# A change to a kernel

A Trainium2 kernel in Tile for eight cores. Each change is traced through the code before it is run; then its result is given, and at the end why.

## The inputs

From the reference program:

~~~python
D_MODEL = 1024
BATCH = 1
SEQ = 256
DEPTH = 2
HEAD_DIM = 64
NSA_HEADS = 12
NSA_KV_HEADS = 4
NSA_GROUP = NSA_HEADS // NSA_KV_HEADS
NSA_WIDTH = NSA_HEADS * HEAD_DIM
NSA_KV_WIDTH = NSA_KV_HEADS * HEAD_DIM
N_BRANCH = 3
CMP_LEN = 32
CMP_STRIDE = 16
CMP_HIDDEN = 4 * HEAD_DIM
SEL_BLOCK = 64
SEL_TOP = 16
WINDOW = 512
Q_BLOCK = 128
GMLP_CHUNK = 128
GMLP_GROUPS = 12
GMLP_WIDTH = 3 * D_MODEL // 4
GMLP_GROUP_DIM = GMLP_WIDTH // GMLP_GROUPS
MEM_LEN = 256
MEM_HEADS = 4
MEM_WIDTH = MEM_HEADS * HEAD_DIM
D_FF = -(-8 * D_MODEL // (3 * 256)) * 256
ROPE_THETA = 10000.0
NORM_EPS = 1e-6
NEG_INF = -1e30
FORCE_BONUS = 1e4
NSA_IN = NSA_WIDTH + 6 * NSA_KV_WIDTH + N_BRANCH * NSA_HEADS + MEM_WIDTH
GMLP_IN = 2 * GMLP_WIDTH + MEM_WIDTH
kernel_name = 'hybrid_gmlp_nsa_interleaved'
_first_inputs = setup_float32
~~~

## The kernel

This version passes the check below. Parts that the changes do not touch are left out, as marked.

~~~python
import numpy as np
import ml_dtypes
import concourse.bass as bass
from concourse import mybir
BF = mybir.dt.bfloat16
F32 = mybir.dt.float32
A = mybir.AluOpType
ACT = mybir.ActivationFunctionType
AX = mybir.AxisListType.X
G8 = [list(range(8))]
ALL = ("core_a", "core_b", "hbm")
EPS = 1e-6
def input_shard_spec():
    return {
        "ffn_w_gate": (None, None, ALL),
        "ffn_w_up": (None, None, ALL),
        "ffn_w_down": (None, None, ALL),
        "gmlp_w_out": (None, None, ALL),
        "nsa_w_out": (None, None, ALL),
    }
def _tables():
    bf = ml_dtypes.bfloat16
    t = {}
    t["ident"] = np.eye(128, dtype=np.float32).astype(bf)
    t["identf"] = np.eye(128, dtype=np.float32)
    s = np.arange(128)
    t["tril"] = (0.5 * (s[:, None] <= s[None, :])).astype(np.float32).astype(bf)
# ... lines 28 to 34 stand in the diff
    t["maskc"] = np.concatenate([mc, np.zeros((256, 1), np.float32)], 1).reshape(2, 128, 16).astype(bf)
    t["valid"] = okc.any(-1).astype(np.float32).reshape(2, 128, 1)
    half = 32
    inv = (10000.0 ** (-np.arange(half, dtype=np.float32) / half)).astype(np.float32)
    ang = tok[:, None].astype(np.float32) * inv[None, :]
    co, si = np.cos(ang), np.sin(ang)
    cs = np.concatenate([co, co, -si, si], 1).astype(np.float32)
    t["cs"] = cs.reshape(2, 128, 128)
    return t
def kernel(tc, ins, outs):
    nc = tc.nc
    out = outs[0]
    with (
        tc.sbuf_pool(name="sb", bufs=1) as sb,
        tc.tile_pool(name="pp", bufs=7, space=bass.MemoryType.PSUM) as pp,
        tc.tile_pool(name="pw", bufs=1, space=bass.MemoryType.PSUM) as pw,
        nc.allow_non_contiguous_dma("weight slices"),
    ):
        with tc.manual_schedule():
            _body(tc, nc, ins, out, sb, pp, pw)
def _body(tc, nc, ins, out, sb, pp, pw):
    F = {"svA": 1, "E1": 256, "E2": 256, "E2s": 2, "E4": 256, "E4s": 2, "E5": 256, "E6": 256, "E6s": 2, "y": 256, "ys": 2}
    F.update({f"a{l}{t}": 256 for l in range(2) for t in range(3)})
    bufs = {n: sb.tile([96 if n in ("a02", "a12") else 128, 8, f], F32 if f < 256 else BF, name="ex_" + n)
            for n, f in F.items()}
    with tc.collective(replica_groups=G8, shared_outs=[b[:] for b in bufs.values()], sems=len(bufs)) as cc:
# ... lines 61 to 65 left out
        _run(tc, nc, ins, out, sb, pp, pw, bufs, send, recv)
def _run(tc, nc, ins, out, sb, pp, pw, bufs, send, recv):
    tab = {k: nc.inline_tensor(v, name="tb_" + k) for k, v in _tables().items()}
    SYNC = mybir.DependencyInfo(mybir.DependencyClass.Sync, mybir.DependencyReason.DATA)
    def T(name, shape, dt=BF, tag=None):
        return sb.tile(shape, dt, name=name, **({"tag": tag} if tag else {}))
    def ps(name, dt=F32, shape=None):
        if shape is None:
            shape = [128, 512] if dt == F32 else [128, 1024]
        return pp.tile(shape, dt, name=name, tag="ps")
    def after(i, gate):
        tc.add_manual_dep(i.ins, gate.ins.name, SYNC, reason="order")
        return i
    def dma(dst, src, gate=None, eng=None):
        i = (eng or nc.sync).dma_start(out=dst, in_=src)
        if gate is not None:
            after(i, gate)
        return i
    def mm(o, l, r, start, stop):
        return nc.tensor.matmul(o, lhsT=l, rhs=r, start=start, stop=stop)
    kp = lambda ap: ap.rearrange("(k p) n -> p k n", p=128)
    def bc(ap, n):
        return ap.unsqueeze(2).to_broadcast([ap.shape[0], ap.shape[1], n])
    wsrc = T("wsrc", [128, 128])
    nc.vector.memset(wsrc[:], 0.5)
    pdum = pw.tile([128, 512], F32, name="pdum")
    def warm(n):
        for _ in range(n):
            mm(pdum[:].rearrange("p (a n) -> p a n", a=4), wsrc[:], wsrc[:].unsqueeze(1).to_broadcast([128, 4, 128]), True, True)
    x, mem = ins["x"], ins["mem"]
# ... lines 96 to 102 stand in the diff
    dma(nmix[:], rows("norm_mix"), eng=nc.scalar)
    dma(ident[:], tab["ident"][:, :], eng=nc.scalar)
    nc.scalar.preload_act_table(ACT.Gelu_apprx_tanh)
    pid = nc.partition_id()
    c = pid // 4
    j = pid % 4
    xn = T("xn", [128, 1024])
    dma(xn[:], x[0, bass.ds(c * 128, 128), :])
    wv_t = T("wv_t", [128, 8, 256])
    dma(wv_t[:], kp(wi[0])[:, :, bass.ds(j * 192 + 768, 256)])
# ... lines 113 to 121 stand in the diff
    load_kvm(0, 0)
    load_kvm(0, 1)
    wu_t = T("wu_t", [128, 8, 256])
    dma(wu_t[:], kp(wi[0])[:, :, bass.ds(j * 192, 256)])
    def load_wout(name, w, gate=None):
        t = T(name, [128, 4, 256])
        dma(t[0:96], w[0, 0:768].rearrange("(j p h) n -> p j (h n)", j=4, h=2), gate)
        dma(t[96:128], w[0, 768:1024].rearrange("(j p h) n -> p j (h n)", j=4, h=2), gate)
        return t
    def load_ffn_up(l, gates):
        g = T(f"wg{l}", [128, 8, 352], tag="wg")
        u = T(f"wup{l}", [128, 8, 352], tag="wup")
        dma(g[:], kp(ins["ffn_w_gate"][l]), gates[0])
        for h in range(2):
            dma(u[:, 4 * h:4 * h + 4], kp(ins["ffn_w_up"][l])[:, 4 * h:4 * h + 4], gates[1 + h])
        return g, u
    def load_ffn_down(l, gate=None):
        a = T(f"wda{l}", [128, 8, 256], tag="wda")
        b = T(f"wdb{l}", [96, 8, 128], tag="wdb")
        v = ins["ffn_w_down"][l].rearrange("(r q) n -> r q n", r=8)
        dma(a[:], v[:, 0:256, :].rearrange("r (p h) n -> p r (h n)", h=2), gate)
# ... lines 143 to 170 stand in the diff
    for k in range(8):
        o = (k % 5) * 128
        nc.tensor.transpose(pxt[k // 5][:, o:o + 128], xn[:, k * 128:(k + 1) * 128], ident[:])
    for a, b in ((0, 3), (3, 5)):
        nc.vector.tensor_tensor(xTs[0][:, a:b, :], pxt[0][:, a * 128:b * 128].rearrange("p (k n) -> p k n", k=b - a),
# ... lines 176 to 182 stand in the diff
        for k in range(8):
            q, i = slot(k)
            o = i * 256 + t * 128
            nc.tensor.transpose(pmt[q][:, o:o + 128], memn_[:, t, k * 128:(k + 1) * 128], ident[:])
    mem_transposes(pmt, 0)
    pv = ps("pv")
    for k in range(8):
        mm(pv[:, 0:192], xT(k), wv_t[:, k, 0:192], k == 0, k == 7)
# ... lines 191 to 197 stand in the diff
    dma(ws[:], ins["gmlp_w_s"][0, bass.ds(j * 3, 3)].rearrange("g t s -> t g s"), sv_i)
    tril = T("tril", [128, 128])
    dma(tril[:], tab["tril"][:, :], sv_i)
    xr = T("xr", [128, 2, 128])
# ... lines 202 to 215 stand in the diff
            q, i = slot(k)
            src = pmt[q][:, i * 256:(i + 1) * 256]
            g = vT[:, 16 + 8 * l + k:17 + 8 * l + k]
            if k >= n:
                nc.scalar.activation(memT[q][:, i, :], src, ACT.Copy, scale=g)
            else:
                nc.vector.tensor_scalar(memT[q][:, i, :], src, g, None, op0=A.mult)
        return memT
    memT0 = mem_evac(0, pmt, 6)
# ... lines 225 to 237 stand in the diff
            off = (1280, 1792, 768, 1024, 1536, 2048)[i]
# ... lines 239 to 254 stand in the diff
            pkvm = ps(f"pkvm{l}_{t}")
# ... lines 256 to 349 stand in the diff
        for h in range(2):
            nc.tensor.transpose(pt[:, h * 128:(h + 1) * 128], mov[:, h, :], ident[:])
        warm(n_warm)
        mine = T(f"{name}_m", [128, 256])
        m_i = nc.vector.tensor_copy(mine[:], pt[:, 0:256])
        recv(name, send(name, mine[:]))
        return bufs[name], m_i
    def out_proj(po, every, wo, first):
        ev = every[:].rearrange("p (c j) (h t) -> p j h c t", c=2, h=2)
        for jj in range(4):
            for h in range(2):
                mm(po[:, 0:256], wo[:, jj, h * 128:(h + 1) * 128], ev[:, jj, h], first and jj == 0 and h == 0,
                   jj == 3 and h == 1)
    def send_x(name, xg, sq, n_warm):
        pst = ps(f"{name}_ps")
        for t in range(2):
            mm(pst[:, t:t + 1], sq[:, t * 128:(t + 1) * 128], ones_b[:], True, True)
        warm(n_warm)
        st = T(f"{name}_st", [128, 2], F32)
        st_i = nc.vector.tensor_copy(st[:], pst[:, 0:2])
        inc = send(name, xg[:])
        inc2 = send(name + "s", st[:])
        recv(name, inc)
        recv(name + "s", inc2)
        return bufs[name], st_i
# ... lines 375 to 381 stand in the diff
        rows_ = (128, 128, 96)
# ... lines 383 to 388 stand in the diff
        def gate(t):
# ... lines 390 to 402 stand in the diff
        for t in range(3):
            pg[t], pu_[t] = ps(f"pg{l}_{t}"), ps(f"pu{l}_{t}")
            if t == 0:
                pr = ps(f"prs{l}")
        product(pg[0], wg, 0)
        product(pu_[0], wu, 0, 0, 2)
        for tt in range(2):
            mm(pr[:, tt * 128:(tt + 1) * 128], rs[:, tt:tt + 1].to_broadcast([128, 128]), identf[:], True, True)
        nc.scalar.copy(rb[:], pr[:, 0:256])
        product(pu_[0], wu, 0, 2, 8)
        product(pg[1], wg, 1)
# ... lines 414 to 436 stand in the diff
    g_ffn0, g_mix1, g_ffn1 = gcol[:, 3:4], gcol[:, 0:1], gcol[:, 4:5]
    out_proj(px1, e1, wo0, False)
    x1 = T("x1", [128, 256], F32)
    xg1 = T("xg1", [128, 256])
    sq1 = T("sq1", [128, 256])
    xg1_i = nc.vector.tensor_scalar(xg1[:], px1[:, 0:256], g_ffn0, None, op0=A.mult)
    nc.scalar.activation(sq1[:], px1[:, 0:256], ACT.Square)
    nc.scalar.copy(x1[:], px1[:, 0:256])
    pmt1 = [ps(f"pmt1_{q}", BF) for q in range(3)]
    mem_transposes(pmt1, 0)
    e2, st2 = send_x("E2", xg1, sq1, 0)
    mem_transposes(pmt1, 1)
    warm(1)
    px2 = ps("px2")
    mm(px2[:, 0:256], identf[:], x1[:], True, False)
    rs2 = norms("E2")
    memT1 = mem_evac(1, pmt1, 4)
    ffd0 = load_ffn_down(0, st2)
# ... lines 455 to 473 stand in the diff
    def down_T(po, evs, t, wda, wdb):
        for r in range(8):
            l = wda[:, r, t * 128:(t + 1) * 128] if t < 2 else wdb[:, r, :]
            mm(po[:, 0:256], l, evs[t][:, r, :], False, t == 2 and r == 7)
    for t in range(3):
        down_T(px2, a0, t, *ffd0)
    x2 = T("x2", [128, 256], F32)
    xg2 = T("xg2", [128, 256])
    nc.vector.tensor_scalar(xg2[:], px2[:, 0:256], g_mix1, None, op0=A.mult)
    sq2 = T("sq2", [128, 256])
    nc.scalar.activation(sq2[:], px2[:, 0:256], ACT.Square)
# ... lines 485 to 497 stand in the diff
    dma(maskc[:], tab["maskc"][bass.ds(c, 1)].rearrange("o p n -> (o p) n"), st4)
    dma(valid[:], tab["valid"][bass.ds(c, 1)].rearrange("o p n -> (o p) n"), st4)
    dma(cmp_w1["cv"][:], kp(ins["nsa_cv_w1"][0]), st4)
    wo1 = load_wout("wo1", ins["nsa_w_out"], st4)
    ffn1 = load_ffn_up(1, [st4] * 3)
    gfin = T("gfin", [128, 128])
# ... lines 504 to 552 stand in the diff
        nc.vector.tensor_tensor(t1[:], src, co, op=A.mult)
        for h in range(2):
            o = slice(32 * h, 32 * h + 32)
            i_ = slice(32 - 32 * h, 64 - 32 * h)
            ix = (slice(None),) * (len(shape) - 1)
            nc.vector.tensor_tensor(t2[ix + (o,)], src[ix + (i_,)], si[ix + (o,)], op=A.mult)
# ... lines 559 to 565 stand in the diff
         csr[:, :, 64:128].unsqueeze(2).to_broadcast([128, 2, 2, 64]), kr[:])
# ... lines 567 to 576 stand in the diff
    for h in range(3):
# ... lines 578 to 612 stand in the diff
    hp = T("hp", [128, 2, 2, 1], F32)
    hvs = {}
    def hidden(i, n):
        hvs[i] = ps(f"phid{i}")
        for ht in range(2):
            for m in range(16):
                mm(hvs[i][:, ht * 16:ht * 16 + 16], cmp_w1[n][:, m, ht * 128:(ht + 1) * 128], kb[i][:, :, m], m == 0, m == 15)
    def hidden_sum(i):
        hv = hvs[i][:, 0:32].rearrange("p (a n) -> p a n", n=16)
        nc.vector.tensor_copy(hp[:, i], hv[:, :, 15:16])
        nc.vector.tensor_tensor(hh[:, i], hv[:, :, 0:15], hp[:, i].to_broadcast([128, 2, 15]), op=A.add)
    def hidden_tanh(i):
# ... lines 625 to 682 stand in the diff
    cd = T("cd", [128, 3, 15], F32)
# ... lines 684 to 734 stand in the diff
    warm(2)
    nc.scalar.preload_act_table(ACT.Silu)
    px3 = ps("px3")
    mm(px3[:, 0:256], identf[:], x2[:], True, False)
    e5, _ = gather_features("E5", mo1, 6)
    out_proj(px3, e5, wo1, False)
    x3 = T("x3", [128, 256], F32)
    xg3 = T("xg3", [128, 256])
    nc.vector.tensor_scalar(xg3[:], px3[:, 0:256], g_ffn1, None, op0=A.mult)
    sq3 = T("sq3", [128, 256])
    nc.scalar.activation(sq3[:], px3[:, 0:256], ACT.Square)
    nc.scalar.copy(x3[:], px3[:, 0:256])
    warm(2)
    e6, st6 = send_x("E6", xg3, sq3, 5)
    rs6 = norms("E6")
    ffd1 = load_ffn_down(1, st6)
    a1 = ffn_act(1, e6, rs6, *ffn1)
    wda, wdb = ffd1
    y = T("y", [128, 2, 128])
    sty = T("sty", [128, 2], F32)
    pos = [ps(f"px4_{tt}") for tt in range(2)]
    for tt in range(2):
        mm(pos[tt][:, 0:128], x3[:, tt * 128:(tt + 1) * 128], identf[:], True, False)
    for t in range(3):
        for tt in range(2):
            for r in range(8):
                w = wda[:, r, t * 128:(t + 1) * 128] if t < 2 else wdb[:, r, :]
# ... lines 762 to 768 stand in the diff
    recv("ys", inc2)
    rsy = norms("y")
    recv("y", inc)
    ye = bufs["y"]
    ot = T("ot", [128, 2, 8, 128])
    outv = out[0].rearrange("(t p) n -> p t n", p=128)
    for tt, a, b in ((0, 0, 2), (0, 2, 8), (1, 0, 8)):
        nc.vector.tensor_scalar(ot[:, tt, a:b, :], ye[:, a:b, tt * 128:(tt + 1) * 128], rsy[:, tt:tt + 1], None, op0=A.mult)
        nc.sync.dma_start(out=outv[:, tt, a * 128:b * 128], in_=ot[:, tt, a:b, :].rearrange("p r n -> p (r n)"))
~~~

## The check

Each version is built for the chip and then run in the instruction-level simulator with its race detector on. The run must end, and the outputs must be finite and agree with the reference within bounds. A version can fail by a data race, a semaphore race, a deadlock, NaN or inf, wrong values, a read of memory that it has not written, or a refusal by the build. The simulator fills memory that was never written with NaN and refuses most reads of bytes that still belong to an earlier tile. Tile gives a tile its slot at its first write; tiles of one tag take their slots in the order in which the code first writes them, while other ready work may be reordered; a deadlock over slots is found when the kernel is built.

## Change 1, to the kernel above

~~~diff
--- before.py
+++ after.py
@@ -28,7 +28,9 @@
     tok = np.arange(256)
     key = np.arange(256)
     m = np.where(key[None, :] <= tok[:, None], 0.0, -1e30).astype(np.float32)
-    t["mask"] = m.reshape(2, 128, 256).astype(bf)
+    m = m.reshape(2, 128, 256)
+    t["mask"] = np.stack([m, m.reshape(2, 128, 2, 128).transpose(0, 3, 2, 1).reshape(2, 128, 256)], 2).astype(bf)
+    t["half"] = (0.5 * (np.arange(192)[None, :] // 64 == np.arange(3)[:, None])).astype(np.float32).astype(bf)
     ce = np.arange(15) * 16 + 31
     okc = ce[None, :] <= tok[:, None]
     mc = np.where(okc, 0.0, -1e30).astype(np.float32)
@@ -96,7 +98,9 @@
     wi, wn, wkvm = ins["gmlp_w_in"], ins["nsa_w_in"], ins["w_mem_kv"]
     ident = T("ident", [128, 128])
     nmix = T("nmix", [16, 128])
-    vecs = T("vecs", [44, 128])
+    vecs = T("vecs", [32, 128])
+    bsr = T("bsr", [3, 128])
+    half = T("half", [3, 192])
     memn_ = T("memn_", [128, 2, 1024])
     rows = lambda n: ins[n].rearrange("l (k p) -> (l k) p", p=128)
     dma(memn_[:, 0, :], mem[0, 0:128], eng=nc.scalar)
@@ -113,9 +117,10 @@
     dma(memn_[:, 1, :], mem[0, 128:256])
     dma(vecs[0:16, :], rows("norm_mem"))
     dma(vecs[16:32, :], rows("norm_ffn"))
-    dma(vecs[32:44, :], ins["gmlp_b_s"][0])
-    wmq = [T(f"wmq{l}", [128, 8, 64]) for l in range(2)]
-    dma(wmq[0][:], kp(wi[0])[:, :, bass.ds(j * 64 + 1536, 64)])
+    dma(bsr[:], ins["gmlp_b_s"][0, bass.ds(j * 3, 3)])
+    dma(half[:], tab["half"][:, :])
+    wmq = T("wmq", [128, 8, 64])
+    dma(wmq[:], kp(wi[0])[:, :, bass.ds(j * 64 + 1536, 64)])
     wkvl = [T(f"wkvl{l}", [128, 8, 2, 64]) for l in range(2)]
     def load_kvm(l, i, gate=None):
         dma(wkvl[l][:, :, i, :], kp(wkvm[l])[:, :, bass.ds(j * 64 + 256 * i, 64)], gate)
@@ -143,28 +148,29 @@
         dma(b[:], v[:, 256:352, :].rearrange("r p n -> p r n"), gate)
         return a, b
     ones_b = T("ones_b", [128, 1])
-    nc.gpsimd.memset(ones_b[:], 1.0)
-    mhalf = T("mhalf", [128, 8], F32)
-    nc.gpsimd.memset(mhalf[:], -0.5)
+    nc.gpsimd.memset(ones_b[:], 1.0 / 1024)
+    kvn = [T(f"kvn{l}", [128, 2, 129]) for l in range(2)]
+    vo = T("vo", [128, 2, 2, 65])
+    for l in range(2):
+        nc.gpsimd.memset(kvn[l][:, :, 128:129], 1.0)
+    nc.gpsimd.memset(vo[:, :, :, 64:65], 1.0)
     junk = T("junk", [128, 1024])
     junk2 = T("junk2", [128, 1024])
-    def rsqrt(name, ss, n, scale):
-        me = T(name + "_e", [128, n], F32)
+    def rsqrt(name, ms, n):
         r = T(name, [128, n], F32)
-        nc.vector.tensor_scalar(me[:], ss, scale, EPS, op0=A.mult, op1=A.add)
-        nc.gpsimd.tensor_tensor(r[:], me[:], mhalf[:, 0:n], op=A.pow)
+        nc.gpsimd.tensor_scalar(r[:], ms, EPS, -0.5, op0=A.add, op1=A.pow)
         return r
     pvec = ps("pvec", BF)
     warm(5)
     nc.tensor.transpose(pvec[:, 0:16], nmix[:], ident[0:16, 0:16])
     warm(3)
-    vT = T("vT", [128, 60], F32)
+    vT = T("vT", [128, 48], F32)
     nc.vector.tensor_copy(vT[:, 0:16], pvec[:, 0:16])
     msm = T("msm", [128, 2], F32)
-    nc.vector.scalar_tensor_tensor(junk2[:], memn_[:, 0, :], 1.0, memn_[:, 0, :], op0=A.mult, op1=A.mult,
+    nc.vector.scalar_tensor_tensor(junk2[:], memn_[:, 0, :], 1.0 / 1024, memn_[:, 0, :], op0=A.mult, op1=A.mult,
                                    accum_out=msm[:, 0:1])
     msx = T("msx", [128, 1], F32)
-    nc.scalar.activation(junk[:], xn[:], ACT.Square, accum_out=msx[:])
+    nc.scalar.activation(junk[:], xn[:], ACT.Square, scale=1.0 / 32, accum_out=msx[:])
     xTs = [T("xTa", [128, 5, 128]), T("xTb", [128, 3, 128])]
     xT = lambda k: xTs[k // 5][:, k % 5, :]
     pxt = [ps("pxta", BF), ps("pxtb", BF)]
@@ -176,7 +182,7 @@
                                 bc(vT[:, a:b], 128), op=A.mult)
     for k in (5, 6, 7):
         nc.scalar.activation(xT(k), pxt[1][:, (k - 5) * 128:(k - 4) * 128], ACT.Copy, scale=vT[:, k:k + 1])
-    rsx = rsqrt("rsx", msx[:], 1, 1.0 / 1024)
+    rsx = rsqrt("rsx", msx[:], 1)
     pmt = [ps(f"pmt0_{q}", BF) for q in range(3)]
     slot = lambda k: (0, k) if k < 4 else (1 + (k - 4) // 2, k % 2)
     def mem_transposes(pmt, t):
@@ -191,7 +197,7 @@
     v = T("v", [128, 192], F32)
     nc.scalar.activation(v[:], pv[:, 0:192], ACT.Gelu_apprx_tanh, scale=rsx[:, 0:1])
     sv = T("sv", [128, 1], F32)
-    sv_i = nc.scalar.activation(junk[:, 0:192], v[:], ACT.Square, accum_out=sv[:])
+    sv_i = nc.scalar.activation(junk[:, 0:192], v[:], ACT.Square, scale=768 ** -0.5, accum_out=sv[:])
     gv = T("gv", [128, 192])
     dma(gv[:], ins["gmlp_v_norm"][0:1, bass.ds(j * 192, 192)].to_broadcast([128, 192]), sv_i)
     ws = T("ws", [128, 3, 128])
@@ -202,14 +208,12 @@
     dma(xr[:], x[0, :, bass.ds(pid * 128, 128)].rearrange("(t p) n -> p t n", p=128), sv_i)
     wo0 = load_wout("wo0", ins["gmlp_w_out"], sv_i)
     pvec2 = ps("pvec2", BF)
-    nc.tensor.transpose(pvec2[:, 0:44], vecs[:], ident[0:44, 0:44])
-    nc.vector.tensor_copy(vT[:, 16:60], pvec2[:, 0:44])
-    bs = T("bs", [128, 3], F32)
-    nc.vector.tensor_scalar(bs[:], vT[:, bass.ds(j * 3 + 48, 3)], 0.5, None, op0=A.mult)
+    nc.tensor.transpose(pvec2[:, 0:32], vecs[:], ident[0:32, 0:32])
+    nc.vector.tensor_copy(vT[:, 16:48], pvec2[:, 0:32])
     rsc0 = T("rsc0", [128, 1], F32)
     nc.vector.tensor_scalar(rsc0[:], rsx[:], 0.125, None, op0=A.mult)
     mem_transposes(pmt, 1)
-    nc.scalar.activation(junk[:], memn_[:, 1, :], ACT.Square, accum_out=msm[:, 1:2])
+    nc.scalar.activation(junk[:], memn_[:, 1, :], ACT.Square, scale=1.0 / 32, accum_out=msm[:, 1:2])
     def mem_evac(l, pmt, n):
         memT = [T(f"memT{l}_{q}", [128, (4, 2, 2)[q], 256], tag=f"memT{q}") for q in range(3)]
         for k in range(8):
@@ -225,13 +229,14 @@
     nc.scalar.preload_act_table(ACT.Exp)
     svA = bufs["svA"]
     inc0 = send("svA", sv[:])
-    rsm = rsqrt("rsm", msm[:], 2, 1.0 / 1024)
+    rsm = rsqrt("rsm", msm[:], 2)
     w0 = recv("svA", inc0)
     ffn0_g = T("wg0", [128, 8, 352], tag="wg")
     ffn0_u = T("wup0", [128, 8, 352], tag="wup")
     dma(ffn0_g[:], kp(ins["ffn_w_gate"][0]), w0)
     dma(ffn0_u[:, 0:4], kp(ins["ffn_w_up"][0])[:, 0:4], w0)
-    dma(wmq[1][:], kp(wn[0])[:, :, bass.ds(j * 64 + 2340, 64)], w0)
+    wq = T("wq", [128, 8, 330])
+    dma(wq[:, :, 0:64], kp(wn[0])[:, :, bass.ds(j * 64 + 2340, 64)], w0)
     wkv = T("wkv", [128, 8, 6, 64])
     def load_wkv(slots, gate):
         for i in slots:
@@ -239,16 +244,13 @@
             dma(wkv[:, :, i, :], kp(wn[0])[:, :, bass.ds(j * 64 + off, 64)], gate)
     load_wkv((1,), w0)
     kmT = [T(f"kmT{l}", [64, 256]) for l in range(2)]
-    kvn = [T(f"kvn{l}", [128, 2, 128]) for l in range(2)]
     qmT = [T(f"qmT{l}", [64, 128]) for l in range(2)]
     pmq = ps("pmq")
     for k in range(8):
-        mm(pmq[0:64, 0:128], wmq[0][:, k, :], xT(k), k == 0, k == 7)
-    nc.vector.tensor_copy(qmT[0][:], pmq[0:64, 0:128])
-    pu = ps("pu")
-    def u_product():
-        for k in range(8):
-            mm(pu[:, 0:192], xT(k), wu_t[:, k, 0:192], k == 0, k == 7)
+        mm(pmq[:, 0:64], xT(k), wmq[:, k, :], k == 0, k == 7)
+    qmr0 = T("qmr0", [128, 64])
+    nc.vector.tensor_scalar(qmr0[:], pmq[:, 0:64], rsc0[:, 0:1], None, op0=A.mult)
+    pqm0 = ps("pqm0", BF)
     warm(4)
     def mem_kv(l, memT, rsm):
         for t in range(2):
@@ -256,94 +258,92 @@
             for k in range(8):
                 mm(pkvm[:, 0:128], memT[slot(k)[0]][:, slot(k)[1], t * 128:(t + 1) * 128],
                    wkvl[l][:, k].rearrange("p i n -> p (i n)"), k == 0, k == 7)
-            nc.vector.tensor_scalar(kvn[l][:, t, :], pkvm[:, 0:128], rsm[:, t:t + 1], None, op0=A.mult)
+            nc.vector.tensor_scalar(kvn[l][:, t, 0:128], pkvm[:, 0:128], rsm[:, t:t + 1], None, op0=A.mult)
     def mem_kT(l):
         pkt = ps(f"pkmT{l}", BF)
         for t in range(2):
             nc.tensor.transpose(pkt[0:64, t * 128:(t + 1) * 128], kvn[l][:, t, 0:64], ident[:])
         nc.scalar.copy(kmT[l][:], pkt[0:64, 0:256])
+    nc.tensor.transpose(pqm0[0:64, 0:128], qmr0[:], ident[:])
+    nc.vector.tensor_copy(qmT[0][:], pqm0[0:64, 0:128])
     mem_kv(0, memT0, rsm)
+    pu = ps("pu")
+    def u_product(k0, k1):
+        for k in range(k0, k1):
+            mm(pu[:, 0:192], xT(k), wu_t[:, k, 0:192], k == 0, k == 7)
+    u_product(0, 6)
     mem_kT(0)
-    u_product()
-    pws = ps("pws", BF)
-    for g in range(3):
-        nc.tensor.transpose(pws[:, g * 128:(g + 1) * 128], ws[:, g, :], ident[:])
-    wsT = T("wsT", [128, 3, 128])
-    nc.vector.tensor_tensor(wsT[:], pws[:, 0:384].rearrange("p (g n) -> p g n", g=3),
-                            tril[:].unsqueeze(1).to_broadcast([128, 3, 128]), op=A.mult)
+    u_product(6, 8)
     vg = T("vg", [128, 192], F32)
     nc.vector.tensor_tensor(vg[:], v[:], gv[:], op=A.mult)
     sv1 = T("sv1", [128, 1], F32)
     nc.vector.tensor_reduce(sv1[:], svA[:, bass.ds(c * 4, 4), 0], axis=AX, op=A.add)
-    rsv = rsqrt("rsv", sv1[:], 1, 1.0 / 768)
+    rsv = rsqrt("rsv", sv1[:], 1)
     class MemAttention:
-        def __init__(self, l, rsc):
-            self.l, self.rsc = l, rsc
+        def __init__(self, l):
+            self.l = l
         def scores(self):
             l = self.l
             self.sc = ps(f"msc{l}")
             mm(self.sc[:, 0:256], qmT[l][:], kmT[l][:], True, True)
+            for t in range(2):
+                mm(self.sc[:, 256 + t * 128:384 + t * 128], kmT[l][:, t * 128:(t + 1) * 128], qmT[l][:], t == 0, False)
         def max(self):
-            l = self.l
-            mx = T(f"mmx{l}", [128, 1], F32)
-            nc.vector.reduce_max(mx[:], self.sc[:, 0:256], axis=AX, negate=True)
-            self.nb = T(f"mnb{l}", [128, 1], F32)
-            nc.vector.tensor_tensor(self.nb[:], mx[:], self.rsc, op=A.mult)
+            self.nm = T(f"mnm{self.l}", [128, 1])
+            nc.vector.reduce_max(self.nm[:], self.sc[:, 0:256], axis=AX, negate=True)
+        def sub(self):
+            mm(self.sc[:, 256:512].rearrange("p (t n) -> p t n", t=2), self.nm[:, 0:1].to_broadcast([128, 128]),
+               ident[:].unsqueeze(1).to_broadcast([128, 2, 128]), False, True)
         def exp(self):
-            l = self.l
-            self.p = T(f"mp{l}", [128, 256])
-            self.sm = T(f"msum{l}", [128, 1], F32)
-            nc.scalar.activation(self.p[:], self.sc[:, 0:256], ACT.Exp, bias=self.nb[:, 0:1], scale=self.rsc,
-                                 accum_out=self.sm[:])
-        def transposes(self):
-            self.pt = ps(f"mpt{self.l}", BF)
-            for t in range(2):
-                nc.tensor.transpose(self.pt[:, t * 128:(t + 1) * 128], self.p[:, t * 128:(t + 1) * 128], ident[:])
-        def copy(self):
-            l = self.l
-            self.rc = T(f"mrc{l}", [128, 1], F32)
-            nc.vector.reciprocal(self.rc[:], self.sm[:])
-            self.pT = T(f"mpT{l}", [128, 256])
-            nc.vector.tensor_copy(self.pT[:], self.pt[:, 0:256])
+            self.pT = T(f"mpT{self.l}", [128, 256])
+            nc.scalar.activation(self.pT[:], self.sc[:, 256:512], ACT.Exp)
         def values(self):
             l = self.l
             self.po = ps(f"mpo{l}")
             for t in range(2):
-                mm(self.po[:, 0:64], self.pT[:, t * 128:(t + 1) * 128], kvn[l][:, t, 64:128], t == 0, t == 1)
+                mm(self.po[:, 0:65], self.pT[:, t * 128:(t + 1) * 128], kvn[l][:, t, 64:129], t == 0, t == 1)
+        def recip(self):
+            self.rc = T(f"mrc{self.l}", [128, 1], F32)
+            nc.vector.reciprocal(self.rc[:], self.po[:, 64:65])
         def out(self, mo):
             nc.scalar.activation(mo[:, 192:256], self.po[:, 0:64], ACT.Copy, scale=self.rc[:, 0:1])
-    ma0 = MemAttention(0, rsc0[:, 0:1])
+    ma0 = MemAttention(0)
     ma0.scores()
+    pws = ps("pws", BF)
+    for g in range(3):
+        nc.tensor.transpose(pws[:, g * 128:(g + 1) * 128], ws[:, g, :], ident[:])
     z = T("z", [128, 192], F32)
     z2 = T("z2", [128, 192], F32)
     nc.vector.tensor_scalar(z[:], pu[:, 0:192], rsx[:, 0:1], None, op0=A.mult)
     nc.scalar.activation(z2[:], z[:], ACT.Square)
     ma0.max()
+    ma0.sub()
+    px1 = ps("px1")
+    for t in range(2):
+        mm(px1[:, t * 128:(t + 1) * 128], xr[:, t, :], ident[:], t == 0, False)
     nc.vector.scalar_tensor_tensor(z2[:], z2[:], 1.0 / 0.044715, z[:], op0=A.add, op1=A.mult)
-    ma0.exp()
     tu = T("tu", [128, 192], F32)
     nc.scalar.activation(tu[:], z2[:], ACT.Tanh, scale=0.044715 * 0.7978845608028654)
     vn = T("vn", [128, 192])
     nc.vector.tensor_scalar(vn[:], vg[:], rsv[:, 0:1], None, op0=A.mult)
-    warm(4)
-    ma0.transposes()
+    wsT = T("wsT", [128, 3, 128])
+    nc.vector.tensor_tensor(wsT[:], pws[:, 0:384].rearrange("p (g n) -> p g n", g=3),
+                            tril[:].unsqueeze(1).to_broadcast([128, 3, 128]), op=A.mult)
+    ma0.exp()
     pmx = ps("pmx")
+    mm(pmx[:, 0:192], bsr[:], half[:], True, False)
+    warm(2)
     for g in range(3):
-        mm(pmx[:, g * 64:(g + 1) * 64], wsT[:, g, :], vn[:, g * 64:(g + 1) * 64], True, True)
-    ma0.copy()
+        mm(pmx[:, g * 64:(g + 1) * 64], wsT[:, g, :], vn[:, g * 64:(g + 1) * 64], False, g == 2)
     ma0.values()
     warm(3)
     u = T("u", [128, 192], F32)
     nc.vector.scalar_tensor_tensor(u[:], tu[:], 1.0, z[:], op0=A.add, op1=A.mult)
     mo0 = T("mo0", [128, 256])
+    ma0.recip()
     ma0.out(mo0)
     nc.scalar.preload_act_table(ACT.Silu)
-    for g in range(3):
-        s = slice(g * 64, (g + 1) * 64)
-        nc.vector.scalar_tensor_tensor(mo0[:, s], pmx[:, s], bs[:, g:g + 1], u[:, s], op0=A.add, op1=A.mult)
-    px1 = ps("px1")
-    for t in range(2):
-        mm(px1[:, t * 128:(t + 1) * 128], xr[:, t, :], ident[:], t == 0, False)
+    nc.vector.tensor_tensor(mo0[:, 0:192], pmx[:, 0:192], u[:], op=A.mult)
     def gather_features(name, mo, n_warm):
         pt = ps(f"{name}_pt", BF)
         mov = mo[:].rearrange("p (f h) -> p h f", h=2)
@@ -375,7 +375,7 @@
     def norms(name):
         ss = T(f"{name}_ss", [128, 2], F32)
         nc.vector.tensor_reduce(ss[:], bufs[name + "s"][:].rearrange("p r t -> p t r"), axis=AX, op=A.add)
-        return rsqrt(f"{name}_rs", ss[:], 2, 1.0 / 1024)
+        return rsqrt(f"{name}_rs", ss[:], 2)
     identf = T("identf", [128, 128], F32)
     def ffn_act(l, every, rs, wg, wu, loads=None):
         rb = T(f"rb{l}", [128, 256], F32)
@@ -383,6 +383,7 @@
         cols = (slice(0, 256, 2), slice(1, 256, 2), slice(256, 352))
         pg, pu_, incs = {}, {}, {}
         s1 = [T(f"s1_{l}_{t}", [128, 256], F32, tag=f"s1_{t}") for t in range(3)]
+        s2 = [T(f"s2_{l}_{t}", [128, 256], F32, tag=f"s2_{t}") for t in range(3)]
         def product(p, w, t, k0=0, k1=8):
             for k in range(k0, k1):
                 mm(p[0:rows_[t], 0:256], w[:, k, cols[t]], every[:, k, :], k == 0, k == 7)
@@ -390,13 +391,13 @@
             m = rows_[t]
             nc.vector.tensor_tensor(s1[t][0:m], pg[t][0:m, 0:256], rb[0:m], op=A.mult)
             nc.scalar.activation(s1[t][0:m], s1[t][0:m], ACT.Silu)
-        def scale(t):
+        def up(t):
             m = rows_[t]
-            nc.vector.tensor_tensor(s1[t][0:m], s1[t][0:m], rb[0:m], op=A.mult)
+            nc.vector.tensor_tensor(s2[t][0:m], pu_[t][0:m, 0:256], rb[0:m], op=A.mult)
         def finish(t):
             m = rows_[t]
             mine = T(f"act_m{l}_{t}", [m, 256])
-            m_i = nc.vector.tensor_tensor(mine[:], pu_[t][0:m, 0:256], s1[t][0:m], op=A.mult)
+            m_i = nc.vector.tensor_tensor(mine[:], s2[t][0:m], s1[t][0:m], op=A.mult)
             if loads is not None:
                 loads(t, m_i)
             incs[t] = send(f"a{l}{t}", mine[:])
@@ -414,23 +415,17 @@
         product(pu_[1], wu, 1)
         product(pg[2], wg, 2)
         product(pu_[2], wu, 2)
-        gate(0)
-        scale(0)
-        finish(0)
-        gate(1)
-        scale(1)
-        finish(1)
-        gate(2)
-        scale(2)
-        finish(2)
+        for t in range(3):
+            gate(t)
+            up(t)
+            finish(t)
         for t in range(3):
             recv(f"a{l}{t}", incs[t])
         return [bufs[f"a{l}{t}"] for t in range(3)]
     e1, m1 = gather_features("E1", mo0, 5)
     dma(ffn0_u[:, 4:8], kp(ins["ffn_w_up"][0])[:, 4:8], m1)
     dma(identf[:], tab["identf"][:, :], m1)
-    wq = T("wq", [128, 8, 272])
-    dma(wq[:, :, 256:265], kp(wn[0])[:, :, bass.ds(j * 9 + 2304, 9)], m1)
+    dma(wq[:, :, 64:73], kp(wn[0])[:, :, bass.ds(j * 9 + 2304, 9)], m1)
     load_wkv((0,), m1)
     gcol = T("gcol", [128, 5], F32)
     nc.vector.tensor_copy(gcol[:].unsqueeze(2), vT[:, 0:48].rearrange("p (a k) -> p a k", k=8)[:, 1:6, bass.ds(pid, 1)])
@@ -455,19 +450,19 @@
     cs = T("cs", [128, 2, 128], F32)
     pe = T("pe", [16, 2, 128])
     w2 = T("w2", [128, 2, 2, 64])
-    mask = T("mask", [128, 256])
+    mask = T("mask", [128, 2, 256])
     maskc = T("maskc", [128, 16])
     valid = T("valid", [128, 1], F32)
     for l in range(2):
         load_kvm(1, l, st2)
-    dma(mask[:], tab["mask"][bass.ds(c, 1)].rearrange("o p n -> (o p) n"), st2)
+    dma(mask[:], tab["mask"][bass.ds(c, 1)].rearrange("o p a n -> (o p) a n"), st2)
     dma(cs[:], tab["cs"].rearrange("t p n -> p t n"), st2)
     for i, n in enumerate(("k", "v")):
         dma(pe[:, i, :], ins[f"nsa_pe_{n}"][0].rearrange("(m l) d -> m (l d)", l=2), st2)
         dma(w2[:, i], kp(ins[f"nsa_c{n}_w2"][0]), st2)
     def loads0(t, gate):
         if t == 2:
-            dma(wq[:, :, 0:256], kp(wn[0])[:, :, bass.ds(j * 192, 256)], gate)
+            dma(wq[:, :, 73:329], kp(wn[0])[:, :, bass.ds(j * 192, 256)], gate)
             load_wkv((2,), gate)
     a0 = ffn_act(0, e2, rs2, ffn0_g, ffn0_u, loads0)
     nc.scalar.preload_act_table(ACT.Exp)
@@ -485,13 +480,17 @@
     nc.scalar.copy(x2[:], px2[:, 0:256])
     warm(1)
     e4, st4 = send_x("E4", xg2, sq2, 0)
+    w2f = T("w2f", [128, 2, 2, 64], F32)
+    nc.scalar.activation(w2f[:], w2[:], ACT.Copy, scale=0.5)
+    w2k = T("w2k", [128, 2, 2, 64], F32)
+    nc.gpsimd.tensor_copy(w2k[:], w2f[:, 0].unsqueeze(2).to_broadcast([128, 2, 2, 64]))
+    mem_kv(1, memT1, rsm)
     rs4 = norms("E4")
-    mem_kv(1, memT1, rsm)
     kb = [T(f"kb{i}", [128, 16, 16]) for i in range(2)]
     ppe = ps("ppe", BF)
     for i in range(2):
         nc.tensor.transpose(ppe[:, i * 16:(i + 1) * 16], pe[:, i, :], ident[0:16, 0:16])
-    warm(3)
+    warm(2)
     load_wkv((3, 4, 5), st4)
     cmp_w1 = {n: T(n + "w1", [128, 16, 256]) for n in ("ck", "cv")}
     dma(cmp_w1["ck"][:], kp(ins["nsa_ck_w1"][0]), st4)
@@ -504,49 +503,45 @@
     dma(gfin[:], ins["norm_final"][bass.ds(pid * 128, 128)].unsqueeze(0).to_broadcast([128, 128]), st4)
     for i in range(2):
         nc.scalar.copy(kb[i][:, 15, :], ppe[:, i * 16:(i + 1) * 16])
-    w2f = T("w2f", [128, 2, 2, 64], F32)
-    nc.scalar.activation(w2f[:], w2[:], ACT.Copy, scale=0.5)
-    w2k = T("w2k", [128, 2, 2, 64], F32)
-    nc.gpsimd.tensor_copy(w2k[:], w2f[:, 0].unsqueeze(2).to_broadcast([128, 2, 2, 64]))
+    xo = T("xo", [128, 8, 128])
+    nc.vector.tensor_copy(xo[:], e4[:, :, bass.ds(c * 128, 128)])
+    csr = T("csr", [128, 2, 128], F32)
+    rsc = T("rsc", [128, 1], F32)
+    nc.vector.tensor_scalar(rsc[:], rs4[:, bass.ds(c, 1)], 0.125, None, op0=A.mult)
+    nc.vector.tensor_scalar(csr[:, 0, :], cs[:, 0, :], rs4[:, 0:1], None, op0=A.mult)
+    nc.scalar.activation(csr[:, 1, :], cs[:, 1, :], ACT.Copy, scale=rs4[:, 1:2])
+    hrs = T("hrs", [128, 1], F32)
+    nc.vector.tensor_scalar(hrs[:], rsc[:], 4.0, None, op0=A.mult)
+    cso = T("cso", [128, 128], F32)
+    nc.gpsimd.tensor_scalar(cso[:].unsqueeze(1), cs[:, bass.ds(c, 1), :], rsc[:, 0:1], None, op0=A.mult)
     pk = ps("pk")
     for t in range(2):
         for k in range(8):
             mm(pk[:, t * 128:(t + 1) * 128], e4[:, k, t * 128:(t + 1) * 128],
                wkv[:, k, 0:2, :].rearrange("p s n -> p (s n)"), k == 0, k == 7)
-    xo = T("xo", [128, 8, 128])
-    nc.vector.tensor_copy(xo[:], e4[:, :, bass.ds(c * 128, 128)])
-    csr = T("csr", [128, 2, 128], F32)
-    for t in range(2):
-        nc.vector.tensor_scalar(csr[:, t, :], cs[:, t, :], rs4[:, t:t + 1], None, op0=A.mult)
-    rsc = T("rsc", [128, 1], F32)
-    nc.vector.tensor_scalar(rsc[:], rs4[:, bass.ds(c, 1)], 0.125, None, op0=A.mult)
-    hrs = T("hrs", [128, 1], F32)
-    cso = T("cso", [128, 128], F32)
-    nc.gpsimd.tensor_scalar(cso[:].unsqueeze(1), cs[:, bass.ds(c, 1), :], rsc[:, 0:1], None, op0=A.mult)
+    mem_kT(1)
     pq = ps("pq")
     for k in range(8):
-        mm(pq[:, 0:192], xo[:, k, :], wq[:, k, 0:192], k == 0, k == 7)
-    pgt = ps("pgt")
-    for k in range(8):
-        mm(pgt[:, 0:9], xo[:, k, :], wq[:, k, 256:265], k == 0, k == 7)
-    pmq1 = ps("pmq1")
-    for k in range(8):
-        mm(pmq1[0:64, 0:128], wmq[1][:, k, :], xo[:, k, :], k == 0, k == 7)
-    nc.scalar.copy(qmT[1][:], pmq1[0:64, 0:128])
-    mem_kT(1)
-    nc.vector.tensor_scalar(hrs[:], rsc[:], 4.0, None, op0=A.mult)
-    gt = T("gt", [128, 3, 3], F32)
-    nc.scalar.activation(gt[:].rearrange("p h b -> p (h b)"), pgt[:, 0:9], ACT.Tanh, scale=hrs[:, 0:1])
-    gtv = T("gtv", [128, 3], F32)
+        mm(pq[:, 0:265], xo[:, k, :], wq[:, k, 0:265], k == 0, k == 7)
     pkm = ps("pkm")
-    pvv = [ps(f"pvv{t}") for t in range(2)]
     for t in range(2):
         for k in range(8):
             mm(pkm[:, t * 64:(t + 1) * 64], e4[:, k, t * 128:(t + 1) * 128], wkv[:, k, 2, :], k == 0, k == 7)
+    gt = T("gt", [128, 3, 3], F32)
+    nc.scalar.activation(gt[:].rearrange("p h b -> p (h b)"), pq[:, 64:73], ACT.Tanh, scale=hrs[:, 0:1])
+    qmr1 = T("qmr1", [128, 64])
+    nc.scalar.activation(qmr1[:], pq[:, 0:64], ACT.Copy, scale=rsc[:, 0:1])
+    pvv = {}
     def v_product(t):
+        pvv[t] = ps(f"pvv{t}")
         for k in range(8):
             mm(pvv[t][:, 0:192], e4[:, k, t * 128:(t + 1) * 128],
                wkv[:, k, 3:6, :].rearrange("p s n -> p (s n)"), k == 0, k == 7)
+    vcm = [T(f"vcm{t}", [128, 64]) for t in range(2)]
+    def v_copy(t):
+        nc.scalar.activation(vo[:, t, :, 0:64], pvv[t][:, 64:192].rearrange("p (b n) -> p b n", b=2), ACT.Copy,
+                             scale=rs4[:, t:t + 1])
+        nc.scalar.activation(vcm[t][:], pvv[t][:, 0:64], ACT.Copy, scale=rs4[:, t:t + 1])
     def rope(name, shape, src, co, si, dst):
         t1 = T(name + "_1", shape, F32)
         t2 = T(name + "_2", shape, F32)
@@ -559,7 +554,6 @@
         nc.vector.tensor_tensor(dst, t1[:], t2[:], op=A.add)
     kr = T("kr", [128, 2, 2, 64])
     kcr = T("kcr", [128, 2, 64])
-    vr = T("vr", [128, 2, 192])
     qr = T("qr", [128, 3, 64])
     rope("krope", [128, 2, 2, 64], pk[:, 0:256].rearrange("p (t s n) -> p t s n", t=2, s=2),
          csr[:, :, 0:64].unsqueeze(2).to_broadcast([128, 2, 2, 64]),
@@ -567,10 +561,12 @@
     pkt = ps("pkt", BF)
     for t in range(2):
         nc.tensor.transpose(pkt[:, t * 128:(t + 1) * 128], kr[:, t].rearrange("p s n -> p (s n)"), ident[:])
-    v_product(0)
+    nc.tensor.transpose(pkt[0:64, 512:640], qmr1[:], ident[:])
     kT = T("kT", [128, 256])
     nc.scalar.copy(kT[:], pkt[:, 0:256])
-    rope("qrope", [128, 3, 64], pq[:, 0:192].rearrange("p (h n) -> p h n", h=3),
+    nc.scalar.copy(qmT[1][:], pkt[0:64, 512:640])
+    v_product(0)
+    rope("qrope", [128, 3, 64], pq[:, 73:265].rearrange("p (h n) -> p h n", h=3),
          cso[:, 0:64].unsqueeze(1).to_broadcast([128, 3, 64]), cso[:, 64:128].unsqueeze(1).to_broadcast([128, 3, 64]), qr[:])
     pqt = ps("pqt", BF)
     qT = T("qT", [128, 3, 128])
@@ -578,35 +574,60 @@
         for b in range(2):
             nc.tensor.transpose(pqt[64 * b:64 * b + 64, h * 128:(h + 1) * 128], qr[:, h, :], ident[:])
     nc.scalar.copy(qT[:].rearrange("p h n -> p (h n)"), pqt[:, 0:384])
+    v_copy(0)
     v_product(1)
     rope("kcrope", [128, 2, 64], pkm[:, 0:128].rearrange("p (t n) -> p t n", t=2), csr[:, :, 0:64], csr[:, :, 64:128], kcr[:])
     idp = ident[:].rearrange("p (n l) -> p l n", l=2)
-    pkb = [ps(f"pkb{i}") for i in range(2)]
-    def blocks(i):
+    pkb = {}
+    def blocks(i, eng):
+        pkb[i] = ps(f"pkb{i}")
         for t in range(2):
             for l in range(2):
-                mm(pkb[i][64 * l:64 * l + 64, 64 * t:64 * t + 64], (kcr[:, t, :], vr[:, t, 0:64])[i], idp[:, l], True, True)
+                mm(pkb[i][64 * l:64 * l + 64, 64 * t:64 * t + 64], (kcr[:, t, :], vcm[t][:])[i], idp[:, l], True, True)
         win = pkb[i][:, 0:128].rearrange("p (a m) -> p a m", m=8)
         for mh in range(2):
-            nc.scalar.copy(kb[i][:, 0:15, 8 * mh:8 * mh + 8], win[:, mh:mh + 15, :])
-    nmx = T("nmx", [128, 3, 2], F32)
-    sums = T("sums", [128, 3, 2], F32)
-    pall = T("pall", [128, 3, 2, 256])
-    scs = {}
-    def scores(hs, b):
-        scs[hs, b] = ps(f"sc{hs[0]}_{b}")
-        for i, h in enumerate(hs):
-            o = scs[hs, b][:, i * 256:(i + 1) * 256]
-            mm(o, ident[:], mask[:], True, False)
-            mm(o, qT[64 * b:64 * b + 64, h, :], kT[64 * b:64 * b + 64, :], False, True)
-    def row_max(hs, b):
-        n = len(hs)
-        nc.vector.reduce_max(nmx[:, hs[0]:hs[0] + n, b], scs[hs, b][:, 0:n * 256].rearrange("p (h n) -> p h n", h=n),
-                             axis=AX, negate=True)
-    def exps(hs, b):
-        for i, h in enumerate(hs):
-            nc.scalar.activation(pall[:, h, b, :], scs[hs, b][:, i * 256:(i + 1) * 256], ACT.Exp,
-                                 bias=nmx[:, h, b:b + 1], accum_out=sums[:, h, b:b + 1])
+            eng(kb[i][:, 0:15, 8 * mh:8 * mh + 8], win[:, mh:mh + 15, :])
+    nm = T("nm", [128, 3, 2])
+    pns, pss, pTs, pos_ = {}, {}, {}, {}
+    def scores(h):
+        pns[h] = ps(f"pn{h}")
+        for b in range(2):
+            mm(pns[h][:, b * 256:(b + 1) * 256], qT[64 * b:64 * b + 64, h, :], kT[64 * b:64 * b + 64, :], True, True)
+    def scores_T(h):
+        pss[h] = ps(f"ps{h}")
+        mm(pss[h][:, 0:512].rearrange("p (b n) -> p b n", b=2), ident[:],
+           mask[:, 1, :].unsqueeze(1).to_broadcast([128, 2, 256]), True, False)
+        for b in range(2):
+            for t in range(2):
+                o = (2 * b + t) * 128
+                mm(pss[h][:, o:o + 128], kT[64 * b:64 * b + 64, t * 128:(t + 1) * 128], qT[64 * b:64 * b + 64, h, :],
+                   False, False)
+    def row_max(h):
+        for b in range(2):
+            nc.vector.tensor_tensor_reduce(out=junk[:, 0:256], in0=pns[h][:, b * 256:(b + 1) * 256], in1=mask[:, 0, :],
+                                           scale=-1.0, scalar=3e38, op0=A.add, op1=A.min, accum_out=nm[:, h, b:b + 1])
+    def sub(h):
+        for b in range(2):
+            mm(pss[h][:, b * 256:(b + 1) * 256].rearrange("p (t n) -> p t n", t=2),
+               nm[:, h, b:b + 1].to_broadcast([128, 128]), ident[:].unsqueeze(1).to_broadcast([128, 2, 128]), False, b == 1)
+    def exps(h):
+        pTs[h] = T(f"pT{h}", [128, 512])
+        nc.scalar.activation(pTs[h][:], pss[h][:, 0:512], ACT.Exp)
+    def values(h):
+        pos_[h] = ps(f"po{h}")
+        for b in range(2):
+            for t in range(2):
+                o = (2 * b + t) * 128
+                mm(pos_[h][:, b * 65:b * 65 + 65], pTs[h][:, o:o + 128], vo[:, t, b, :], t == 0, t == 1)
+    coef = T("coef", [128, 3, 2], F32)
+    ob = T("ob", [128, 3, 2, 64], F32)
+    osum = T("osum", [128, 3, 64], F32)
+    def combine(h):
+        po = pos_[h][:, 0:130].rearrange("p (b n) -> p b n", b=2)
+        nc.vector.reciprocal(coef[:, h, :].unsqueeze(2), po[:, :, 64:65])
+        nc.vector.tensor_tensor(coef[:, h, :], coef[:, h, :], gt[:, h, 1:3], op=A.mult)
+        nc.vector.tensor_tensor(ob[:, h], po[:, :, 0:64], bc(coef[:, h, :], 64), op=A.mult)
+        nc.vector.tensor_tensor(osum[:, h], ob[:, h, 0], ob[:, h, 1], op=A.add)
     th = T("th", [128, 2, 2, 15], F32)
     s2 = T("s2", [128, 2, 2, 15], F32)
     hh = T("hh", [128, 2, 2, 15], F32)
@@ -625,58 +646,49 @@
         nc.scalar.activation(th[:, i], hh[:, i], ACT.Tanh, scale=0.5)
     def hidden_silu(i):
         nc.vector.scalar_tensor_tensor(s2[:, i], th[:, i], 1.0, hh[:, i], op0=A.add, op1=A.mult)
-    pts, pTs = {}, {}
-    def p_transposes(h):
-        pts[h] = ps(f"pt{h}", BF)
-        for b in range(2):
-            for t in range(2):
-                o = (2 * b + t) * 128
-                nc.tensor.transpose(pts[h][:, o:o + 128], pall[:, h, b, t * 128:(t + 1) * 128], ident[:])
-    def p_copy(h, eng):
-        pTs[h] = T(f"pT{h}", [128, 512])
-        eng(pTs[h][:], pts[h][:, 0:512])
-    A0, A1, A2, A3 = ((0, 1), 0), ((0, 1), 1), ((2,), 0), ((2,), 1)
-    ma1 = MemAttention(1, rsc[:, 0:1])
-    blocks(0)
-    for t in range(2):
-        nc.scalar.activation(vr[:, t, :], pvv[t][:, 0:192], ACT.Copy, scale=rs4[:, t:t + 1])
+    ma1 = MemAttention(1)
     nc.vector.tensor_scalar(gt[:], gt[:], 0.5, 0.5, op0=A.mult, op1=A.add)
+    gtv = T("gtv", [128, 3], F32)
     nc.vector.tensor_scalar(gtv[:], gt[:, :, 0], valid[:, 0:1], None, op0=A.mult)
-    scores(*A0)
-    row_max(*A0)
-    scores(*A1)
-    row_max(*A1)
-    exps(*A0)
+    blocks(0, nc.scalar.copy)
+    scores(0)
+    row_max(0)
+    scores_T(0)
+    scores(1)
+    row_max(1)
+    v_copy(1)
     hidden(0, "ck")
+    sub(0)
+    exps(0)
     hidden_sum(0)
-    scores(*A2)
-    scores(*A3)
+    hidden_tanh(0)
+    scores(2)
+    row_max(2)
+    hidden_silu(0)
+    scores_T(1)
+    blocks(1, nc.scalar.copy)
+    sub(1)
+    exps(1)
     ma1.scores()
-    row_max(*A2)
-    hidden_tanh(0)
-    hidden_silu(0)
-    exps(*A1)
-    row_max(*A3)
+    ma1.max()
     pkc = ps("pkc")
     for ht in range(2):
         mm(pkc[:, 0:15], w2k[:, ht].rearrange("p a n -> p (a n)"), s2[:, 0, ht, :], ht == 0, ht == 1)
-    exps(*A2)
-    ma1.max()
     kst = T("kst", [128, 15])
     nc.vector.tensor_copy(kst[:], pkc[:, 0:15])
     nc.vector.tensor_tensor(kst[64:128], pkc[64:128, 0:15], kst[64:128], op=A.subtract)
-    exps(*A3)
-    p_transposes(0)
-    p_copy(0, nc.vector.tensor_copy)
-    warm(1)
+    values(0)
+    combine(0)
+    scores_T(2)
+    sub(2)
+    exps(2)
+    ma1.sub()
+    ma1.exp()
     pcs = ps("pcs")
     for h in range(3):
         o = pcs[:, h * 16:h * 16 + 15]
         mm(o, ident[:], maskc[:, 0:15], True, False)
         mm(o, qT[:, h, :], kst[:], False, True)
-    ma1.exp()
-    blocks(1)
-    p_transposes(1)
     pcv = pcs[:, 0:48].rearrange("p (h n) -> p h n", h=3)[:, :, 0:15]
     cmx = T("cmx", [128, 3], F32)
     nc.vector.reduce_max(cmx[:], pcv, axis=AX)
@@ -684,51 +696,36 @@
     nc.vector.tensor_tensor(cd[:], pcv, bc(cmx[:], 15), op=A.subtract)
     ce = T("ce", [128, 3, 15])
     nc.scalar.activation(ce[:], cd[:], ACT.Exp)
-    p_copy(1, nc.vector.tensor_copy)
     hidden(1, "cv")
     hidden_sum(1)
     hidden_tanh(1)
     hidden_silu(1)
-    p_transposes(2)
-    p_copy(2, nc.scalar.copy)
-    ma1.transposes()
+    values(1)
+    combine(1)
+    values(2)
     pct = ps("pct", BF)
     for h in range(3):
         nc.tensor.transpose(pct[0:15, h * 128:(h + 1) * 128], ce[:, h, :], ident[:])
     pcT = T("pcT", [15, 3, 128])
-    ma1.copy()
-    nc.vector.tensor_copy(pcT[:].rearrange("p h n -> p (h n)"), pct[0:15, 0:384])
+    nc.scalar.copy(pcT[:].rearrange("p h n -> p (h n)"), pct[0:15, 0:384])
+    ma1.values()
     pvc = ps("pvc")
     for ht in range(2):
         mm(pvc[0:15, 0:64], s2[:, 1, ht, :], w2f[:, 1, ht, :], ht == 0, ht == 1)
     vc = T("vc", [15, 64])
     nc.scalar.copy(vc[:], pvc[0:15, 0:64])
-    ma1.values()
+    combine(2)
     csum = T("csum", [128, 3], F32)
     nc.vector.tensor_reduce(csum[:], ce[:], axis=AX, op=A.add)
-    coef = T("coef", [128, 3, 2], F32)
-    nc.vector.reciprocal(coef[:], sums[:])
     coc = T("coc", [128, 3], F32)
     nc.vector.reciprocal(coc[:], csum[:])
-    nc.vector.tensor_tensor(coef[:], coef[:], gt[:, :, 1:3], op=A.mult)
     nc.vector.tensor_tensor(coc[:], coc[:], gtv[:], op=A.mult)
     mo1 = T("mo1", [128, 256])
+    ma1.recip()
     ma1.out(mo1)
-    posw = ps("posw")
-    pos_ = posw[:, 0:384].rearrange("p (h b n) -> p h b n", h=3, b=2)
-    for h in range(3):
-        for b in range(2):
-            for t in range(2):
-                mm(pos_[:, h, b, :], pTs[h][:, (2 * b + t) * 128:(2 * b + t + 1) * 128], vr[:, t, 64 + b * 64:128 + b * 64],
-                   t == 0, t == 1)
     poc = ps("poc")
     for h in range(3):
         mm(poc[:, h * 64:(h + 1) * 64], pcT[:, h, :], vc[:], True, True)
-    ob = T("ob", [128, 3, 2, 64], F32)
-    nc.vector.tensor_tensor(ob[:].rearrange("p h b n -> p (h b) n"), pos_.rearrange("p h b n -> p (h b) n"),
-                            coef[:].rearrange("p h b -> p (h b)").unsqueeze(2).to_broadcast([128, 6, 64]), op=A.mult)
-    osum = T("osum", [128, 3, 64], F32)
-    nc.vector.tensor_tensor(osum[:], ob[:, :, 0, :], ob[:, :, 1, :], op=A.add)
     for h in range(3):
         s = slice(h * 64, (h + 1) * 64)
         nc.vector.scalar_tensor_tensor(mo1[:, s], poc[:, s], coc[:, h:h + 1], osum[:, h, :], op0=A.mult, op1=A.add)
@@ -762,7 +759,7 @@
                 mm(pos[tt][:, 0:128], a1[t][:, r, tt * 128:(tt + 1) * 128], w, False, t == 2 and r == 7)
     for tt in range(2):
         po = pos[tt]
-        nc.scalar.activation(junk[:, 0:128], po[:, 0:128], ACT.Square, accum_out=sty[:, tt:tt + 1])
+        nc.scalar.activation(junk[:, 0:128], po[:, 0:128], ACT.Square, scale=1.0 / 32, accum_out=sty[:, tt:tt + 1])
         nc.vector.tensor_tensor(y[:, tt, :], po[:, 0:128], gfin[:], op=A.mult)
     inc2 = send("ys", sty[:])
     inc = send("y", y[:].rearrange("p t n -> p (t n)"))
~~~

### Trace

1. Hunks in order.
   - Tables: `t["mask"]` becomes [2,128,2,256] (plain and transposed); new `t["half"]` [3,192].
   - Loads: `vecs` shrinks to 32 rows; new `bsr`, `half`; `wmq` is a single tile.
   - Norm helpers: `ones_b` is 1/1024, `rsqrt` is one gpsimd instruction, squares are prescaled. `kvn` is 129 wide, and `vo` gets ones columns.
   - `vT` has 48 columns, `bs` goes, and `wq` is [128,8,330] with three column ranges.
   - `MemAttention`: transposed scores in the upper half of `sc`, with the max subtracted by matmul.
   - gMLP bias goes through `pmx`; `ffn_act` gains `s2`; `px1` opens earlier.
   - NSA: `pq` holds 265 columns. `scores`, `scores_T`, `row_max`, `sub`, `exps`, `values`, `combine` work per head on `pn{h}`, `ps{h}`, `po{h}` of PSUM tag "ps" (7 slots). The instruction order changes.

2. Tables. `m.reshape(2,128,2,128).transpose(0,3,2,1)` is indexed [c, key in half, half, query], so column t*128+q holds the mask of key t*128+p for query q. `pss` columns are (2*b+t)*128+q, and the broadcast of `mask[:, 1, :]` over b agrees. `half[g,n]` is 0.5 where n//64 is g, so `mm(pmx[:, 0:192], bsr[:], half[:], True, False)` gives 0.5*b[g][s], matching the 0.5 in `tril`. Closed.

3. Norm scaling. `scale=1.0 / 32` before Square gives x²/1024. `768 ** -0.5` gives v²/768, summed over four cores in `sv1`. `ones_b` at 1/1024 is exact in bf16 and serves `send_x`. `rsqrt` now computes (ms+EPS)^-0.5. Every printed caller drops its scale: `rsx`, `rsm`, `rsv`, `norms`. `sty` is prescaled for `rsy`. All operands of the gpsimd instruction are in SBUF. Closed.

4. `wq`. Columns 0:64 are loaded at `w0`, 64:73 at `m1`, 73:329 in `loads0` at t=2. The product reads 0:265, all written. Its output takes 265*4 = 1060 bytes of one bank. Readers take 0:64 (`qmr1`), 64:73 (gates), 73:265 (three heads of 64). Closed.

5. Ones columns. `kvn[l][:, :, 128:129]` and `vo[:, :, :, 64:65]` are set by memset, while `mem_kv` writes 0:128 and `v_copy` writes 0:64. `values` reads 64:129 and 0:65. Column 64 of each output is the sum of probabilities, which `recip` and `combine` read. `v_copy(1)` precedes `values(0)`. Closed.

6. Memory attention bits. `sc[:, 0:256]` is written with start. The t=0 transposed product starts again and clears the whole bank's bits but no data; t=1 without start finds clear bits at 384:512 and overwrites. `sub` finds bits set on 256:512 and adds. The Trainium skill's PSUM page says only bits are cleared, so `max` still reads 0:256 intact. Row placement: `qmT` and `kmT` all start at partition 0. Closed.

7. `pmx`: start on 0:192, then g=0,1,2 without start add to set bits. `px1` t=0 starts and t=1 overwrites clear bits; `out_proj` adds with first False. Closed.

8. Rounded maxima. `nm` is bf16, but the same rounded value is subtracted from every key and the sum comes from the same exponentials, so it cancels. `row_max` takes min of -(score+mask), seeded at 3e38; a masked entry becomes +1e30 and loses. One input is PSUM and one SBUF, which is legal. Would a low-precision check refuse a bf16 result? Min and max accumulate nothing by addition; no printed line decides more.

9. Slots. First writes: `pk`, `pkmT1`, `pq`, `pkm`, `pkt`, `pvv0`, `pqt`, `pvv1`, `pkb0`, `pn0`, `ps0`, `pn1`, `phid0`, `pn2`, `ps1`, `pkb1`, `msc1`, `pkc`, `po0`, `ps2`, `pcs`. Seven after `pvv1` comes `ps1`, and `v_copy(1)` stands before it. Seven after `ps0` comes `pkc`, after `exps(0)`. Seven after `ps1` comes `pcs`, after `exps(1)`. In `ffn_act`, `pg` and `pu_` are read in unchanged turn order. No cycle appears.

10. `scores(h)`: is one bank written from two places in the array? `pns[h]` is [128,512] F32, 2048 bytes, exactly one bank. For h=0, b=0: operands `qT[0:64, 0, :]` and `kT[0:64, :]`, output columns 0:256, all four quadrants. For b=1: `qT[64:128, 0, :]` and `kT[64:128, :]`, columns 256:512 of the same bank and same quadrants. K=64 at partition 0 and K=64 at partition 64 are two different row tiles of one tiling mode. h=1 and h=2 repeat this.

11. Does anything order the pair? The two are adjacent in the loop on TensorE, with no matmul over all rows between them and no semaphore. The TensorE page says matmuls on distinct row groups run concurrently, starting about 4 ns apart. The PSUM page says two TensorE writes from different row tiles of one tiling mode into one bank × quadrant raise a collision, and leaves the ordering to software. Tile gives two TensorE instructions queue order only, which does not cover row tiles. The suspicion does not close.

12. The removed form kept them apart: `scs[hs, b] = ps(f"sc{hs[0]}_{b}")` gave b=0 and b=1 separate live tiles, hence separate banks, and each tile saw one 64-row tile plus full-row `ident` products. The change merges the two.

13. `scores_T` has the same shape: after the full-row mask product come b=0 t=0, b=0 t=1, b=1 t=0, b=1 t=1, all into `pss[h]`. The third follows the second directly, rows 64:128 after rows 0:64, same bank. `values`, `sub` and `pcs` use all 128 rows. `blocks` varies output partitions, so it uses column tiles, which may share a bank.

14. Forecast. Data layout, bits, slots and first writes close. The remaining fault is met first at `scores(0)`, on every schedule that keeps its two matmuls adjacent: two row tiles write one PSUM bank unordered. `scores_T` repeats it. The expected failure is a PSUM bank conflict; the doubt is whether the detector tracks row tiles within TensorE.

Verdict before the run: it fails with a data race (chance of passing: 35 in 100).

### Result

The version was refused by the build.

~~~text
AssertionError: tensor_scalar on nc.gpsimd: op0=add and op1=pow must each be one of bypass, add, subtract, mult, max, min, is_equal, is_gt, is_ge, is_le, is_lt, the Pool engine's TENSOR_SCALAR op set (neuron-cc: NCC_IXCG966 "Instruction engine check failed (Pool)"; a bit-vector op pair is a Vector-engine-only form there, NCC_IBIR766). not_equal and the bit-vector ops run on nc.vector.tensor_scalar; divide, pow, mod and abs_max on neither engine's tensor_scalar
~~~

## Why change 1 failed

Another version passed the same check. Against the failing version (the hunks that bear on the fault; 3 others are left out):

~~~diff
--- before.py
+++ after.py
@@ -149,16 +149,25 @@
         return a, b
     ones_b = T("ones_b", [128, 1])
     nc.gpsimd.memset(ones_b[:], 1.0 / 1024)
+    mhalf = T("mhalf", [128, 8], F32)
+    nc.gpsimd.memset(mhalf[:], -0.5)
     kvn = [T(f"kvn{l}", [128, 2, 129]) for l in range(2)]
     vo = T("vo", [128, 2, 2, 65])
     for l in range(2):
         nc.gpsimd.memset(kvn[l][:, :, 128:129], 1.0)
     nc.gpsimd.memset(vo[:, :, :, 64:65], 1.0)
+    kT = T("kT", [128, 2, 256])
+    for b in range(2):
+        nc.gpsimd.memset(kT[64 - 64 * b:128 - 64 * b, b, :], 0.0)
     junk = T("junk", [128, 1024])
     junk2 = T("junk2", [128, 1024])
-    def rsqrt(name, ms, n):
+    def rsqrt(name, ms, n, eps=EPS):
+        if eps:
+            me = T(name + "_e", [128, n], F32)
+            nc.vector.tensor_scalar(me[:], ms, eps, None, op0=A.add)
+            ms = me[:]
         r = T(name, [128, n], F32)
-        nc.gpsimd.tensor_scalar(r[:], ms, EPS, -0.5, op0=A.add, op1=A.pow)
+        nc.gpsimd.tensor_tensor(r[:], ms, mhalf[:, 0:n], op=A.pow)
         return r
     pvec = ps("pvec", BF)
     warm(5)
@@ -366,7 +375,7 @@
             mm(pst[:, t:t + 1], sq[:, t * 128:(t + 1) * 128], ones_b[:], True, True)
         warm(n_warm)
         st = T(f"{name}_st", [128, 2], F32)
-        st_i = nc.vector.tensor_copy(st[:], pst[:, 0:2])
+        st_i = nc.vector.tensor_scalar(st[:], pst[:, 0:2], EPS / 8, None, op0=A.add)
         inc = send(name, xg[:])
         inc2 = send(name + "s", st[:])
         recv(name, inc)
@@ -375,7 +384,7 @@
     def norms(name):
         ss = T(f"{name}_ss", [128, 2], F32)
         nc.vector.tensor_reduce(ss[:], bufs[name + "s"][:].rearrange("p r t -> p t r"), axis=AX, op=A.add)
-        return rsqrt(f"{name}_rs", ss[:], 2)
+        return rsqrt(f"{name}_rs", ss[:], 2, EPS if name == "y" else 0)
     identf = T("identf", [128, 128], F32)
     def ffn_act(l, every, rs, wg, wu, loads=None):
         rb = T(f"rb{l}", [128, 256], F32)
~~~

The refused line is the new body of `rsqrt`: `nc.gpsimd.tensor_scalar(r[:], ms, EPS, -0.5, op0=A.add, op1=A.pow)`. The message names exactly that pair, `op0=add and op1=pow`, and lists the operations that a Pool `tensor_scalar` may hold. `add` is on the list and `pow` is not; the message adds that `pow` runs on neither engine's `tensor_scalar`. The rule comes from the message; none of the skill pages cited in the trace gives this operation list. Every call of `rsqrt` builds this instruction, and `rsx = rsqrt("rsx", msx[:], 1)` is the first in the code, so the build stops there, before any of the attention code.

The kernel before the change kept to the rule by splitting the work: a Vector `tensor_scalar` with mult and add, then `nc.gpsimd.tensor_tensor(r[:], me[:], mhalf[:, 0:n], op=A.pow)`.

Hunk 1 restores that form. `mhalf` returns with its memset, the epsilon is added by `nc.vector.tensor_scalar(me[:], ms, eps, None, op0=A.add)`, and the power is again a `tensor_tensor`. That cures the refusal, since the illegal instruction is gone. Hunks 2 and 3 follow from it: `EPS / 8` from each of eight cores sums to `EPS`, so `norms` passes 0 and skips the extra addition, except for `y`.

On a chip. The build refuses this version, so no program exists and nothing reaches a chip.

The trace in hindsight. Step 3 went wrong. It covered the new `rsqrt` and closed with "All operands of the gpsimd instruction are in SBUF". It checked memory and assumed that the operations were legal for Pool. The diff showed the warning: a Vector `tensor_scalar` and a Pool `tensor_tensor` with `A.pow` were fused into one Pool `tensor_scalar`, and no other printed `tensor_scalar` uses `pow`. That made the form unproven; the refusal itself follows only for someone who knows the operation list.

Steps 10 to 14 forecast a bank conflict from two row tiles. Their reading agrees with the PSUM page and with Tile's note on row tiles, but the build ended first, so that fault is not run. The passing version makes `kT` a [128, 2, 256] tile and zeroes the 64 rows that each b does not use, which would let `scores` and `scores_T` contract over all 128 rows; their changed lines are not printed here. Step 14's "met first" was false, since a build refusal precedes any simulation, and the verdict's data race was the wrong kind of failure. Step 9 also miscounts once: in its own list `pcs` is six after `ps1`, and the seventh is `phid1`, which the code likewise writes after `exps(1)`, so its conclusion does not change.

To carry over. When a change fuses two instructions into one on Pool, check each ALU operation against that instruction's own operation set as well as its operands' memory; `pow` accepted in a Pool `tensor_tensor` says nothing about `tensor_scalar`.
